# A change to a kernel

A Trainium2 kernel in Tile. Each change is traced through the code before it is run; then its result is given, and at the end why.

## The inputs

From the reference program:

~~~python
D_MODEL = 1024
BATCH = 1
SEQ = 2048
DEPTH = 1
DN_HEADS = 4
DN_HEAD_DIM = 128
DN_WIDTH = DN_HEADS * DN_HEAD_DIM
CONV_WIDTH = 4
CHUNK = 64
SWA_Q_HEADS = 8
SWA_KV_HEADS = 2
SWA_HEAD_DIM = 64
SWA_GROUP = SWA_Q_HEADS // SWA_KV_HEADS
SWA_WIDTH = SWA_Q_HEADS * SWA_HEAD_DIM
SWA_KV_WIDTH = SWA_KV_HEADS * SWA_HEAD_DIM
WINDOW = 128
ROPE_THETA = 500000.0
ROPE_DIM = SWA_HEAD_DIM // 4
N_BRANCH = 2
BRANCH_WIDTH = DN_WIDTH
DEEPNORM_ALPHA = (2.0 * DEPTH) ** 0.25
DEEPNORM_BETA = (8.0 * DEPTH) ** -0.25
LN_EPS = 1e-5
NORM_EPS = 1e-6
IN_SIZES = (DN_WIDTH, DN_WIDTH, DN_WIDTH,
            DN_WIDTH,
            DN_HEADS, DN_HEADS,
            SWA_WIDTH, SWA_KV_WIDTH, SWA_KV_WIDTH,
            SWA_WIDTH,
            D_MODEL, D_MODEL)
IN_COLS = sum(IN_SIZES)
IN_OFFSETS = tuple(int(o) for o in np.cumsum(IN_SIZES)[:-1])
kernel_name = "hybrid_gdn_swa_sink_deepnorm"
_drawn_inputs = setup_inputs
def setup_inputs(seed: int = 0) -> dict:
    key = jax.random.key(seed)
    ks = jax.random.split(key, 11)
    x = jax.random.normal(ks[0], (BATCH, SEQ, D_MODEL), jnp.float32)
    seg_scale = (1.0, 1.0, DEEPNORM_BETA, 1.0, 1.0, 1.0, 1.0, 1.0, DEEPNORM_BETA, 1.0, 1.0, 1.0)
    col_scale = np.concatenate([np.full((n,), sc, np.float32) for n, sc in zip(IN_SIZES, seg_scale)])
    w_in = (jax.random.normal(ks[1], (DEPTH, D_MODEL, IN_COLS), jnp.float32)
            * (D_MODEL ** -0.5) * jnp.asarray(col_scale, jnp.float32))
    conv_w = jax.random.normal(ks[2], (DEPTH, CONV_WIDTH, 3 * DN_WIDTH), jnp.float32) * (CONV_WIDTH ** -0.5)
    a_log = jnp.log(jax.random.uniform(ks[3], (DEPTH, DN_HEADS), jnp.float32, minval=1.0, maxval=16.0))
    dt = jnp.exp(jax.random.uniform(ks[4], (DEPTH, DN_HEADS), jnp.float32,
                                    minval=float(np.log(1e-3)), maxval=float(np.log(1e-1))))
    dt_bias = dt + jnp.log(-jnp.expm1(-dt))
    dn_norm_w = 1.0 + 0.02 * jax.random.normal(ks[5], (DEPTH, DN_HEAD_DIM), jnp.float32)
    sinks = 0.5 * jax.random.normal(ks[6], (DEPTH, SWA_Q_HEADS), jnp.float32)
    w_branch = (jax.random.normal(ks[7], (DEPTH, N_BRANCH, BRANCH_WIDTH, D_MODEL), jnp.float32)
                * (BRANCH_WIDTH ** -0.5) * DEEPNORM_BETA)
    w_out = jax.random.normal(ks[8], (DEPTH, D_MODEL, D_MODEL), jnp.float32) * (D_MODEL ** -0.5) * DEEPNORM_BETA
    ln_g = 1.0 + 0.02 * jax.random.normal(ks[9], (DEPTH, D_MODEL), jnp.float32)
    ln_b = 0.02 * jax.random.normal(ks[10], (DEPTH, D_MODEL), jnp.float32)
    return {"x": x, "w_in": w_in, "conv_w": conv_w, "a_log": a_log, "dt_bias": dt_bias,
            "dn_norm_w": dn_norm_w, "sinks": sinks, "w_branch": w_branch, "w_out": w_out,
            "ln_g": ln_g, "ln_b": ln_b}
def setup_inputs(seed=0):
    import zlib
    import numpy as np
    out = dict(_drawn_inputs(seed))
    spreads = {}
    factors = {'dt_bias': 2.81, 'dn_norm_w': 33.106, 'sinks': 64.0, 'ln_g': 8.12, 'ln_b': 8.323}
    for name, (base, spread) in spreads.items():
        noise = np.random.default_rng([zlib.crc32(name.encode()), seed]).standard_normal(out[name].shape)
        drawn = base * np.exp(spread * noise) if base else spread * noise
        out[name] = jnp.asarray(drawn.astype(out[name].dtype))
    for name, factor in factors.items():
        out[name] = (out[name] * factor).astype(out[name].dtype)
    return out
~~~

## The kernel

This version passes the check below.

~~~python
from contextlib import ExitStack
import numpy as np
import concourse.bass as bass
import concourse.tile as tile
from concourse import mybir
F32 = mybir.dt.float32
F32R = mybir.dt.float32r
AF = mybir.ActivationFunctionType
ALU = mybir.AluOpType
AX = mybir.AxisListType
PSUM = bass.MemoryType.PSUM
DRAM = bass.MemoryType.DRAM
P = 128
D = 1024
KT = D // P
T = 512
NB = T // P
NH = 4
NEG = -1.0e30
ALPHA = 2.0 ** 0.25
C_ID, C_TRI, C_DM = 0, 128, 256
C_BAND = 384
C_COS, C_SIN = 640, 768
C_X0 = 896
C_SEL = 1024
C_N = C_SEL + NH
PE_R, PE_F, PE_T, PE_Q = 216, 218, 109, 45
LAT_INV, LAT_B, LAT_S, LAT_N, LAT_SM = 30000, 2500, 1600, 9000, 7500
P_ALOG, P_DTB, P_DNW, P_SINK, P_CONV = 0, 4, 8, 9, 17
P_N = 17 + 48
G_AT = {n: i for i, n in enumerate(
    [f"h{h}{j}" for h in range(4) for j in range(4)] + [f"q{g}{i}" for g in range(2) for i in range(2)]
    + [f"zb{t}" for t in range(4)] + [f"g{t}" for t in range(16)] + [f"b{t}" for t in range(8)]
    + [f"o{e}{i}" for e in range(4) for i in range(2)])}
def view(t, off, dims):
    return bass.AP(tensor=t.tensor, offset=t.offset + off, ap=[list(t.ap[0])] + dims)
def build(tc, xt, xn, wk, wg, par, lnp, cst, out, seq=2048):
    nc = tc.nc
    NCH = seq // T
    with ExitStack() as ctx:
        pool = lambda name, bufs, **kw: ctx.enter_context(tc.tile_pool(name=name, bufs=bufs, **kw))
        const = pool("const", 1)
        px = pool("px", 4)
        pw = pool("pw", 3)
        ps_ = pool("psg", 17)
        py = pool("py", 1)
        ph = pool("ph", 1)
        pt = pool("pt", 1)
        pa = pool("pa", 2)
        sm = pool("sm", 2)
        mm = pool("mm", 2, space=PSUM)
        pd = pool("pd", 3, space=PSUM)
        pp = pool("pp", 2, space=PSUM)
        pv = pool("pv", 1, space=PSUM)
        dr = pool("dr", 1, space=DRAM)
        ct = const.tile([P, C_SEL], F32, name="ct")
        nc.sync.dma_start(out=ct, in_=cst[:, :C_SEL])
        prm = const.tile([P, P_N], F32, name="par")
        nc.sync.dma_start(out=prm, in_=par)
        ident = ct[:, C_ID:C_ID + P]
        tri = ct[:, C_TRI:C_TRI + P]
        dmask = ct[:, C_DM:C_DM + P]
        x0 = ct[:, C_X0:C_X0 + P].rearrange("p (c i) -> p c i", i=32)
        band = ct[:, C_BAND:C_BAND + 256]
        cos = ct[:, C_COS:C_COS + P].rearrange("p (n e) -> p n e", e=8)
        sin = ct[:, C_SIN:C_SIN + P].rearrange("p (n e) -> p n e", e=8)
        convw = prm[:, P_CONV:P_CONV + 48].rearrange("p (n e) -> p n e", e=4)
        sink = prm[:, P_SINK:P_SINK + 8]
        ones = tri[:, P - 1:P].to_broadcast([P, P])
        mhalf = const.tile([P, 16], F32, name="mhalf")
        nc.vector.memset(mhalf, -0.5)
        nsink = const.tile([P, 8], F32, name="nsink")
        nc.vector.tensor_scalar(nsink, sink, -1.0, None, ALU.mult)
        nea = const.tile([P, NH], F32, name="nea")
        nc.scalar.activation(nea, prm[:, P_ALOG:P_ALOG + 4], AF.Exp)
        nc.vector.tensor_scalar(nea, nea, -1.0, None, ALU.mult)
        dnw = const.tile([P, 1], F32, name="dnw")
        nc.vector.tensor_scalar(dnw, prm[:, P_DNW:P_DNW + 1], 0.5, None, ALU.mult)
        halo = const.tile([P, 12, 3], F32, name="halo")
        nc.vector.memset(halo, 0.0)
        S = const.tile([P, NH, P], F32, name="S")
        nc.vector.memset(S, 0.0)
        vprev = const.tile([P, P], F32, name="vprev")
        kprev = const.tile([P, P], F32, name="kprev")
        scr_m = [dr.tile([16, 1024], F32, name=f"scrm{i}") for i in range(2)]
        scr_p = [dr.tile([16, 1024], F32, name=f"scrp{i}") for i in range(2)]
        selt = const.tile([8, NH], F32, name="selt")
        nc.sync.dma_start(out=selt, in_=cst[:8, C_SEL:C_SEL + NH])
        sel = const.tile([8, NH], F32R, name="sel")
        nc.vector.tensor_copy(sel, selt)
        state = {"n": 0}
        ctx.enter_context(tc.manual_schedule(engines={mybir.EngineType.PE}))
        def split_w(src, width):
            raw = pw.tile([P, 1056], F32, name="w", bufs=2)[:, :width]
            hi = pw.tile([P, 1056], F32R, name="wh")[:, :width]
            lo = pw.tile([P, 1056], F32R, name="wl")[:, :width]
            nc.sync.dma_start(out=raw, in_=src)
            state["n"] += 1
            if state["n"] % 2:
                nc.vector.tensor_copy(hi, raw)
            else:
                nc.scalar.activation(hi, raw, AF.Copy)
            nc.gpsimd.tensor_tensor(lo, raw, hi.bitcast(F32), ALU.subtract)
            return hi, lo
        def next_w(name, k=8):
            return [w.rearrange("p (k c) -> p k c", k=k) for w in split_w(wg[G_AT[name]], 1024)]
        def prods(ps, terms, n=None):
            last = len(terms) - 1
            cost = PE_R * ps.free_size() / 512
            for i, (sh, sl, mh, ml) in enumerate(terms):
                nc.tensor.matmul(ps, sh, mh, start=(i == 0), stop=False)
                nc.tensor.matmul(ps, sh, ml, start=False, stop=False)
                nc.tensor.matmul(ps, sl, mh, start=False, stop=(i == last))
                if cost * 3 * (i % 2 + 1) > 1000 or i == last:
                    yield cost * 3 * (i % 2 + 1)
        def proj_ct(c, name):
            wh, wl = next_w(name)
            c.ps = mm.tile([P, T], F32, name="mm")
            yield from prods(c.ps, [(wh[:, k], wl[:, k], c.xh[k], c.xl[k]) for k in range(KT)])
        def tok(a, b):
            return a[:, b * P:(b + 1) * P]
        def prod_tc(ps, ah, al, b, ww):
            return prods(ps, [(tok(ah[k], b), tok(al[k], b), ww[k // 4][0][:, k % 4], ww[k // 4][1][:, k % 4])
                              for k in range(KT)])
        def load_x(c):
            c.xh, c.xl = [], []
            for kp in range(4):
                raw = pw.tile([P, 1056], F32, name="w", bufs=2)[:, :1024].rearrange("p (k t) -> p k t", k=2)
                nc.sync.dma_start(out=raw, in_=xt[c.i, :, kp])
                hi = px.tile([P, 2, T], F32R, name="xh")
                lo = px.tile([P, 2, T], F32R, name="xl")
                nc.scalar.activation(hi, raw, AF.Copy)
                nc.vector.tensor_tensor(lo, raw, hi.bitcast(F32), ALU.subtract)
                c.xh += [hi[:, 0], hi[:, 1]]
                c.xl += [lo[:, 0], lo[:, 1]]
        def window_kv(c):
            ww = [[w.rearrange("p (k c) -> p k c", k=4) for w in split_w(wk[i], 1056)] for i in range(2)]
            ba = sm.tile([P, NB, 8], F32, name="ba")
            vb = []
            c.kT = pa.tile([P, P + T], F32, name="kT", bufs=1)
            c.vs = [vprev if c.i else None]
            for b in range(NB):
                ps = mm.tile([P, T], F32, name="mm")[:, :264]
                yield from prod_tc(ps, c.xh, c.xl, b, ww)
                if b >= 2:
                    st.finish(f"kT{b - 2}")
                kr = pa.tile([P, 264], F32, name="kr")
                nc.scalar.activation(kr, ps, AF.Copy)
                nc.vector.tensor_copy(ba[:, b], kr[:, 256:264])
                v = pa.tile([P, P], F32, name="vb", bufs=5)
                nc.vector.tensor_copy(v, kr[:, P:2 * P])
                c.vs.append(v)
                rope(nc, sm, kr, 2, cos[:, c.i * NB + b], sin[:, c.i * NB + b])
                st.spawn(f"kT{b}", key_rows(c, b, kr), 2500)
            st.spawn("decay", decays(c, ba), 5000)
        def key_rows(c, b, kr):
            if not b and c.i:
                nc.vector.tensor_copy(c.kT[:, :P], kprev)
            psk = pv.tile([P, P], F32, name="pv")
            nc.tensor.transpose(psk, kr[:, :P], ident)
            nc.scalar.activation(c.kT[:, (b + 1) * P:(b + 2) * P], psk, AF.Copy)
            yield PE_T, 0
        def decays(c, ba):
            c.beta, c.g = gates_small(nc, sm, ba, nea, prm[:, P_DTB:P_DTB + 4])
            flat = lambda a: a.rearrange("p b h -> p (b h)")
            new = lambda name: sm.tile([P, NB, NH], F32, name=name)
            c.nG, c.kd, c.neG, c.eGl = new("nG"), new("kd"), new("neG"), new("eGl")
            psg = pd.tile([P, T], F32, name="pd")
            nc.tensor.matmul(psg[:, :16], tri, flat(c.g), start=True, stop=True)
            nc.tensor.matmul(psg[:, 16:32], ones, flat(c.g), start=True, stop=True)
            G = psg[:, :16].rearrange("p (b h) -> p b h", h=NH)
            gg = sm.tile([P, NB, 2, NH], F32R, name="ghl", bufs=1)
            nc.vector.tensor_copy(gg[:, :, 0], G)
            nc.vector.tensor_tensor(gg[:, :, 1], G, gg[:, :, 0].bitcast(F32), ALU.subtract)
            nc.vector.tensor_scalar(flat(c.nG), psg[:, :16], -1.0, None, ALU.mult)
            nc.vector.tensor_tensor(flat(c.kd), psg[:, 16:32], flat(c.nG), ALU.add)
            nc.scalar.activation(c.kd, c.kd, AF.Exp)
            nc.scalar.activation(c.neG, c.nG, AF.Exp, scale=-1.0)
            nc.vector.tensor_scalar(c.neG, c.neG, -1.0, None, ALU.mult)
            nc.scalar.activation(flat(c.eGl), psg[:, 16:32], AF.Exp)
            yield 2 * 426, 2000
            psr = pd.tile([P, T], F32, name="pd")
            for b in range(NB):
                nc.tensor.transpose(tok(psr, b)[:8], gg[:, b].bitcast(F32).rearrange("p a h -> p (a h)"), ident)
            c.GT = sm.tile([8, T], F32R, name="GT", bufs=1)
            nc.scalar.activation(c.GT, psr[:8], AF.Copy)
            yield 4 * PE_T, 1000
        def conv_silu(c, j, h):
            yield from proj_ct(c, f"h{h}{j}")
            ps = c.ps
            n = j * 4 + h
            acc = ph.tile([P, T], F32, name="acc")
            nc.scalar.activation(acc, ps, AF.Copy, scale=convw[:, n, 3:4])
            for s in range(1, 4):
                w = convw[:, n, 3 - s:4 - s]
                nc.vector.scalar_tensor_tensor(acc[:, s:], ps[:, :T - s], w, acc[:, s:], ALU.mult, ALU.add)
                nc.vector.scalar_tensor_tensor(acc[:, :s], halo[:, n, 3 - s:], w, acc[:, :s], ALU.mult, ALU.add)
            nc.vector.tensor_copy(halo[:, n], ps[:, T - 3:])
            r = ph.tile([P, T], F32, name="qkv"[j], bufs=(1, 2, 1)[j])
            nc.scalar.activation(r, acc, AF.Tanh, scale=0.5)
            nc.vector.scalar_tensor_tensor(r, r, 1.0, acc, ALU.add, ALU.mult)
            c.qkv[j, h] = r.rearrange("p (b t) -> p b t", b=NB)
        def silu2(c, name):
            yield from proj_ct(c, name)
            n = len(c.z)
            if n >= 3:
                st.finish(("gate0", "gate1", "window0", "window0", "gate2")[n - 3])
            r = ph.tile([P, T], F32, name="z", bufs=3)
            nc.scalar.activation(r, c.ps, AF.Tanh, scale=0.5)
            nc.vector.scalar_tensor_tensor(r, r, 1.0, c.ps, ALU.add, ALU.mult)
            c.z[name] = r
        t4 = lambda name, bufs=1: pt.tile([P, NB, P], F32, name=name, bufs=bufs)
        p4 = lambda: pd.tile([P, NB, P], F32, name="pd")
        junk = sm.tile([P, P], F32, name="junk", bufs=1)
        bc = lambda a: a.unsqueeze(2).to_broadcast([P, NB, P])
        def heads_in(c, h):
            for j in (1, 2, 0):
                if h and j != 1:
                    st.finish(f"{'q v'[j]}done{h - 1}")
                elif h > 1:
                    st.finish(f"delta{h - 2}")
                yield from conv_silu(c, j, h)
            st.spawn(f"delta{h}", delta(c, h), 4500)
        def delta(c, h):
            yield from st.until("decay")
            if h:
                yield from st.until(f"seq{h - 1}")
            q4, k4, v4 = (c.qkv[j, h] for j in range(3))
            psK = p4()
            ksum = sm.tile([P, NB], F32, name="ksum")
            qsum = sm.tile([P, NB], F32, name="qsum")
            ktl = t4("ktl", 2)
            for b in range(NB):
                nc.tensor.transpose(psK[:, b], k4[:, b], ident)
            for b in range(NB):
                nc.scalar.activation(junk, psK[:, b], AF.Square, accum_out=ksum[:, b:b + 1])
            nc.vector.tensor_tensor(ktl, psK, c.kd[:, :, h:h + 1].to_broadcast([P, NB, P]), ALU.mult)
            nc.vector.tensor_scalar(ksum, ksum, 4.0e-6, None, ALU.add)
            nci = sm.tile([P, NB], F32, name="nci")
            nc.vector.reciprocal(nci, ksum)
            cc = sm.tile([P, NB], F32, name="cc")
            nc.vector.tensor_tensor(cc, nci, c.beta[:, :, h], ALU.mult)
            nc.vector.tensor_scalar(nci, cc, -1.0, None, ALU.mult)
            yield 4 * PE_T, LAT_B
            psR = p4()
            nc.tensor.matmul(psR, sel[:, h:h + 1].to_broadcast([8, P]), c.GT, start=True, stop=True)
            dt = t4("dt", 2)
            for b in range(NB):
                nc.vector.scalar_tensor_tensor(dt[:, b], psR[:, b], c.nG[:, b, h:h + 1], dmask, ALU.add, ALU.add)
            nc.scalar.activation(dt, dt, AF.Exp)
            qd = t4("qd", 2)
            nc.scalar.activation(qd, psR, AF.Exp)
            nc.gpsimd.tensor_tensor(qd, qd, q4, ALU.mult)
            yield PE_R, LAT_B
            psKK = p4()
            for b in range(NB):
                nc.tensor.matmul(psKK[:, b], k4[:, b], k4[:, b], start=True, stop=True)
            m2 = t4("m2")
            for b in range(NB):
                nc.vector.scalar_tensor_tensor(m2[:, b], psKK[:, b], nci[:, b:b + 1], dt[:, b], ALU.mult, ALU.mult)
            t0 = st.now
            yield 4 * PE_F, LAT_B
            sm_, sp_ = scr_m[h % 2], scr_p[h % 2]
            at = lambda t, off, dims: bass.AP(tensor=t.tensor, offset=t.offset + off, ap=dims)
            for i in range(4):
                bi = slice(32 * i, 32 * i + 32)
                nc.sync.dma_start(out=at(sm_, 1024 * i, [[32, 32], [4096, NB], [1, 32]]), in_=m2[bi, :, bi])
            su = pt.tile([P, 1024], F32, name="su")
            nc.sync.dma_start(out=su, in_=at(sm_, 0, [[1024, 16], [0, 8], [1, 1024]]))
            xi = pt.tile([P, 4, 32], F32, name="xi")
            small_inverse(nc, pt.tile([P, 4, 32], F32, name="xt"), su, xi, x0)
            nc.sync.dma_start(out=at(sp_, 0, [[P, P], [1, P]]), in_=xi.rearrange("p c i -> p (c i)"))
            p_ = pt.tile([P, NB, 64], F32, name="p_")
            nc.gpsimd.memset(p_[:32, :, 32:], 0.0)
            for i in range(4):
                nc.sync.dma_start(out=p_[32 * i:32 * i + 32, :, 32 * (i % 2):32 * (i % 2) + 32],
                                  in_=at(sp_, 1024 * i, [[32, 32], [4096, NB], [1, 32]]))
            psQ = p4()
            for b in range(NB):
                nc.tensor.transpose(psQ[:, b], q4[:, b], ident)
            for b in range(NB):
                nc.scalar.activation(junk, psQ[:, b], AF.Square, accum_out=qsum[:, b:b + 1])
            yield 4 * PE_T, LAT_B
            psKQ = p4()
            for b in range(NB):
                nc.tensor.matmul(psKQ[:, b], k4[:, b], q4[:, b], start=True, stop=True)
            nc.vector.tensor_tensor(dt, psKQ, dt, ALU.mult)
            st.done.add(f"qdone{h}")
            yield 4 * PE_F, LAT_B
            if h:
                yield from st.until(f"gate{h - 1}")
            psV = p4()
            for b in range(NB):
                nc.tensor.transpose(psV[:, b], v4[:, b], ident)
            rr = sm.tile([P, NB], F32, name="rr")
            rsqrt(nc, sm, rr, ksum, mhalf)
            nc.vector.scalar_tensor_tensor(rr, rr, 0.5, ksum, ALU.mult, ALU.mult)
            vt = t4("vt")
            nc.vector.tensor_tensor(vt, psV, bc(rr), ALU.mult)
            st.done.add(f"vdone{h}")
            q_ = t4("q_")
            nc.gpsimd.memset(q_, 0.0)
            yield 4 * PE_T, max(LAT_B, t0 + LAT_INV - st.now)
            for i in range(4):
                bi = slice(32 * i, 32 * i + 32)
                nc.vector.transpose(q_[bi, :, bi], p_[bi, :, 32 * (i % 2):32 * (i % 2) + 32])
            copy = (lambda o, i: nc.scalar.activation(o, i, AF.Copy), nc.vector.tensor_copy)
            lo, hi = [slice(64 * s, 64 * s + 32) for s in range(2)], [slice(64 * s + 32, 64 * s + 64) for s in range(2)]
            x_ = pt.tile([P, NB, 64], F32, name="x_")
            ps = [p4() for s in range(2)]
            for b in range(NB):
                for s in range(2):
                    nc.tensor.matmul(ps[s][hi[s], b, :32], m2[lo[s], b, hi[s]], p_[lo[s], b, :32], start=True, stop=True)
            for s in range(2):
                copy[s](x_[hi[s], :, :32], ps[s][hi[s], :, :32])
            yield 8 * PE_Q, LAT_B
            ps = [p4() for s in range(2)]
            for b in range(NB):
                for s in range(2):
                    nc.tensor.matmul(ps[s][lo[s], b, :32], x_[hi[s], b, :32], q_[hi[s], b, hi[s]], start=True, stop=True)
            for b in range(NB):
                nc.tensor.matmul(ps[0][hi[0], b, :32], q_[hi[0], b, hi[0]], x_[hi[0], b, :32], start=True, stop=True)
            copy[0](p_[hi[0], :, :32], ps[0][hi[0], :, :32])
            for s in range(2):
                copy[1 - s](q_[lo[s], :, hi[s]], ps[s][lo[s], :, :32])
            yield 12 * PE_Q, LAT_B
            ps = p4()
            for b in range(NB):
                nc.tensor.matmul(ps[64:, b, :64], m2[:64, b, 64:], p_[:64, b], start=True, stop=True)
            copy[0](x_[64:], ps[64:, :, :64])
            yield 4 * PE_T, LAT_B
            ps = p4()
            for b in range(NB):
                nc.tensor.matmul(ps[:64, b, :64], x_[64:, b], q_[64:, b, 64:], start=True, stop=True)
            copy[1](q_[:64, :, 64:], ps[:64, :, :64])
            yield 4 * PE_T, LAT_B
            st.done.add(f"seq{h}")
            psO = p4()
            for b in range(NB):
                psS = pd.tile([P, 3, P], F32, name="pd")
                nc.tensor.matmul(psS[:, 0], k4[:, b], S[:, h], start=True, stop=True)
                bt = sm.tile([P, P], F32, name="bt")
                nc.vector.scalar_tensor_tensor(bt, psS[:, 0], c.neG[:, b, h:h + 1], vt[:, b], ALU.mult, ALU.add)
                yield PE_F, LAT_S
                nc.tensor.matmul(psS[:, 1], q_[:, b], bt, start=True, stop=True)
                wc = sm.tile([P, P], F32, name="wc")
                nc.vector.tensor_scalar(wc, psS[:, 1], cc[:, b:b + 1], None, ALU.mult)
                nc.tensor.matmul(psO[:, b], qd[:, b], S[:, h], start=True, stop=False)
                yield 2 * PE_F, LAT_S
                nc.tensor.matmul(psS[:, 2], ktl[:, b], wc, start=True, stop=True)
                nc.vector.scalar_tensor_tensor(S[:, h], S[:, h], c.eGl[:, b, h:h + 1], psS[:, 2], ALU.mult, ALU.add)
                nc.tensor.matmul(psO[:, b], dt[:, b], wc, start=False, stop=True)
                yield 2 * PE_F, LAT_S
            osum = sm.tile([P, NB], F32, name="osum")
            for b in range(NB):
                nc.scalar.activation(junk, psO[:, b], AF.Square, accum_out=osum[:, b:b + 1])
            nc.vector.tensor_scalar(qsum, qsum, 4.0e-6, 128.0e-6, ALU.add, ALU.mult)
            nc.vector.scalar_tensor_tensor(osum, osum, 1.0 / P, qsum, ALU.mult, ALU.add)
            ro = sm.tile([P, NB], F32, name="ro")
            rsqrt(nc, sm, ro, osum, mhalf)
            on = t4("vt")
            nc.vector.tensor_tensor(on, psO, bc(ro), ALU.mult)
            st.spawn(f"gate{h}", delta_gate(c, h, on), LAT_N)
        def delta_gate(c, h, on):
            while f"h{h}3" not in c.z:
                yield 0, 1000
            z2 = c.z[f"h{h}3"]
            if not h:
                c.yAh = py.tile([P, 4, T], F32R, name="yAh")
                c.yAl = py.tile([P, 4, T], F32R, name="yAl")
            psY = p4()
            for b in range(NB):
                nc.tensor.transpose(psY[:, b], on[:, b], ident)
            y = on.rearrange("p b t -> p (b t)")
            nc.vector.scalar_tensor_tensor(y, psY.rearrange("p b t -> p (b t)"), dnw, z2, ALU.mult, ALU.mult)
            nc.scalar.activation(c.yAh[:, h], y, AF.Copy)
            nc.gpsimd.tensor_tensor(c.yAl[:, h], y, c.yAh[:, h].bitcast(F32), ALU.subtract)
            yield 4 * PE_T, 0
        def window_q(c, gp):
            if gp:
                st.finish("window0")
            c.qT = pa.tile([P, NB, 2, P], F32, name="qT", bufs=1)
            ww = [next_w(f"q{gp}{i}", 4) for i in range(2)]
            for bp in range(2):
                ps = mm.tile([P, T], F32, name="mm")
                for b2 in range(2):
                    yield from prod_tc(ps[:, 256 * b2:256 * b2 + 256], c.xh, c.xl, bp * 2 + b2, ww)
                for b2 in range(2):
                    b = bp * 2 + b2
                    if b >= 2:
                        st.finish(f"qT{b - 2}")
                    qr = pa.tile([P, 264], F32, name="kr")
                    nc.scalar.activation(qr[:, :256], ps[:, 256 * b2:256 * b2 + 256], AF.Copy)
                    rope(nc, sm, qr, 4, cos[:, c.i * NB + b], sin[:, c.i * NB + b])
                    st.spawn(f"qT{b}", query_rows(c, b, qr), 3000)
            for g in range(2):
                yield from silu2(c, f"zb{2 * gp + g}")
            st.spawn(f"window{gp}", attend(c, gp), 1500)
        def query_rows(c, b, qr):
            pst = pv.tile([P, 2, P], F32, name="pv")
            for g in range(2):
                nc.tensor.transpose(pst[:, g], tok(qr, g), ident)
            nc.scalar.activation(c.qT[:, b], pst, AF.Copy)
            yield 2 * PE_T, 0
        def attend(c, gp):
            for b in range(NB):
                yield from st.until(f"qT{b}")
            if not gp:
                c.yBh = py.tile([P, 4, T], F32R, name="yBh")
                c.yBl = py.tile([P, 4, T], F32R, name="yBl")
            zb = [c.z[f"zb{2 * gp + g}"] for g in range(2)]
            for b in range(NB):
                k0 = 0 if c.i or b else P
                nk = 256 - k0
                kbs = [1] if k0 else [0, 1]
                psc = [pp.tile([P, 2, 256], F32, name="pp") for _ in range(2)]
                for g in range(2):
                    for v in range(2):
                        vs_ = slice(64 * v, 64 * v + 64)
                        nc.tensor.matmul(psc[v][:, g, k0:], c.qT[vs_, b, g], c.kT[vs_, b * P + k0:b * P + 256], start=True, stop=True)
                ss = []
                for v in range(2):
                    sk = slice(4 * v + 2 * gp, 4 * v + 2 * gp + 2)
                    s = pa.tile([P, 2, 256], F32, name="s")
                    mx = sm.tile([P, 2], F32, name="mx")
                    for g in range(2):
                        nc.vector.tensor_tensor_reduce(s[:, g, k0:], psc[v][:, g, k0:], band[:, k0:], 1.0, 2 * NEG,
                                                       ALU.add, ALU.max, mx[:, g:g + 1])
                    nm = sm.tile([P, 2], F32, name="nm")
                    nc.vector.scalar_tensor_tensor(nm, mx, -0.125, nsink[:, sk], ALU.mult, ALU.min)
                    es = sm.tile([P, 2], F32, name="es")
                    nc.vector.tensor_tensor(es, nm, sink[:, sk], ALU.add)
                    nc.scalar.activation(es, es, AF.Exp)
                    su = sm.tile([P, 2], F32, name="sum")
                    for g in range(2):
                        nc.scalar.activation(s[:, g, k0:], s[:, g, k0:], AF.Exp, bias=nm[:, g:g + 1], scale=0.125,
                                             accum_out=su[:, g:g + 1])
                    nc.vector.tensor_tensor(su, su, es, ALU.add)
                    nc.vector.tensor_scalar(su, su, 2.0, None, ALU.mult)
                    nc.vector.reciprocal(su, su)
                    nc.vector.tensor_tensor(s[:, :, k0:], s[:, :, k0:], su.unsqueeze(2).to_broadcast([P, 2, nk]), ALU.mult)
                    ss.append(s)
                yield 4 * 2 * PE_F, LAT_SM
                pTs = []
                for v in range(2):
                    psp = pp.tile([P, 2, 2, P], F32, name="pp")
                    for kb in kbs:
                        for g in range(2):
                            nc.tensor.transpose(psp[:, kb, g], ss[v][:, g, P * kb:P * kb + P], ident)
                    pT = pa.tile([P, 2, 2, P], F32, name="pT")
                    nc.scalar.activation(pT[:, kbs[0]:], psp[:, kbs[0]:], AF.Copy)
                    pTs.append(pT)
                    yield 4 * PE_T, 1000 if v == 0 else 2000
                psY = pv.tile([P, 2, P], F32, name="pv")
                for kb in kbs:
                    for v in range(2):
                        nc.tensor.matmul(psY[64 * v:64 * v + 64], c.vs[b + kb][:, 64 * v:64 * v + 64], pTs[v][:, kb],
                                         start=(kb == kbs[0]), stop=(kb == 1))
                y = sm.tile([P, 2, P], F32, name="yb", bufs=1)
                bs = slice(b * P, (b + 1) * P)
                for g in range(2):
                    nc.vector.tensor_tensor(y[:, g], psY[:, g], zb[g][:, bs], ALU.mult)
                gs = slice(2 * gp, 2 * gp + 2)
                nc.scalar.activation(c.yBh[:, gs, bs], y, AF.Copy)
                nc.gpsimd.tensor_tensor(c.yBl[:, gs, bs], y, c.yBh[:, gs, bs].bitcast(F32), ALU.subtract)
                yield 4 * 2 * PE_F, 500
            if gp and c.i + 1 < NCH:
                nc.vector.tensor_copy(kprev, c.kT[:, T:])
                nc.vector.tensor_copy(vprev, c.vs[4])
        def gate(c, i):
            yield from proj_ct(c, f"g{i}")
            t = ps_.tile([P, T], F32, name="s")
            nc.scalar.activation(t, c.ps, AF.Tanh, scale=0.5)
            c.sg[i] = t
        def branch(c, d):
            wh, wl = next_w(f"b{d}")
            psA = mm.tile([P, T], F32, name="mm")
            yield from prods(psA, [(wh[:, k], wl[:, k], c.yAh[:, k], c.yAl[:, k]) for k in range(4)])
            psB = mm.tile([P, T], F32, name="mm")
            yield from prods(psB, [(wh[:, 4 + k], wl[:, 4 + k], c.yBh[:, k], c.yBl[:, k]) for k in range(4)])
            a, b = c.sg[d], c.sg[8 + d]
            nc.vector.scalar_tensor_tensor(a, a, 1.0, psA, ALU.add, ALU.mult)
            nc.vector.scalar_tensor_tensor(b, b, 1.0, psB, ALU.add, ALU.mult)
            nc.vector.tensor_tensor(a, a, b, ALU.add)
            hi = ps_.tile([P, T], F32R, name="s")
            nc.scalar.activation(hi, a, AF.Copy)
            lo = ps_.tile([P, T], F32R, name="s")
            nc.gpsimd.tensor_tensor(lo, a, hi.bitcast(F32), ALU.subtract)
            c.mh.append(hi)
            c.ml.append(lo)
        def project(c, eg):
            if not eg:
                c.ra = [py.tile([P, 2, D], F32, name=n) for n in ("yBh", "yBl")]
            ww = [next_w(f"o{eg}{i}", 4) for i in range(2)]
            es = slice(256 * eg, 256 * eg + 256)
            for bp in range(2):
                xr = pa.tile([P, 2, 256], F32, name="s")
                t0 = c.i * T + bp * 256
                nc.sync.dma_start(out=xr, in_=xn[t0:t0 + 256, es].rearrange("(b p) e -> p b e", p=P))
                ps = mm.tile([P, 2, 256], F32, name="mm")
                for b2 in range(2):
                    yield from prod_tc(ps[:, b2], c.mh, c.ml, bp * 2 + b2, ww)
                nc.vector.scalar_tensor_tensor(c.ra[bp][:, :, es], xr, 2.0 * ALPHA, ps, ALU.mult, ALU.add)
        def layer_norm(c):
            last = c.i == NCH - 1
            if last:
                lg = py.tile([P, 2, D], F32, name="yAh")
                nc.sync.dma_start(out=lg, in_=bass.AP(tensor=lnp.tensor, offset=lnp.offset, ap=[[0, P], [D, 2], [1, D]]))
            for b in range(NB):
                r = c.ra[b // 2][:, b % 2]
                bst = sm.tile([P, 2, 6], F32, name="st")
                for i in range(2):
                    nc.vector.bn_stats(bst[:, i], r[:, 512 * i:512 * i + 512])
                mv = sm.tile([P, 2], F32, name="mv")
                nc.vector.bn_aggr(mv, bst)
                va = sm.tile([P, 1], F32, name="va")
                nc.vector.tensor_scalar(va, mv[:, 1:2], 4.0e-5, None, ALU.add)
                rs = sm.tile([P, 1], F32, name="rs")
                rsqrt(nc, sm, rs, va, mhalf)
                nm = sm.tile([P, 1], F32, name="lnm")
                nc.vector.scalar_tensor_tensor(nm, mv[:, 0:1], -1.0, rs, ALU.mult, ALU.mult)
                nc.scalar.activation(r, r, AF.Identity, scale=rs, bias=nm)
                if last:
                    nc.vector.tensor_tensor(r, r, lg[:, 0], ALU.mult)
                    (nc.vector if b % 2 else nc.gpsimd).tensor_tensor(r, r, lg[:, 1], ALU.add)
                    nc.sync.dma_start(out=out[c.i * T + b * P:c.i * T + (b + 1) * P], in_=r)
            if last:
                return
            for eg in range(4):
                es = slice(256 * eg, 256 * eg + 256)
                lg = pa.tile([P, 2, 256], F32, name="s")
                nc.sync.dma_start(out=lg, in_=bass.AP(tensor=lnp.tensor, offset=lnp.offset + 256 * eg, ap=[[0, P], [D, 2], [1, 256]]))
                for bp in range(2):
                    r = c.ra[bp][:, :, es]
                    nc.gpsimd.tensor_tensor(r, r, lg[:, 0:1].to_broadcast([P, 2, 256]), ALU.mult)
                    nc.gpsimd.tensor_tensor(r, r, lg[:, 1:2].to_broadcast([P, 2, 256]), ALU.add)
            for bp in range(2):
                t0 = c.i * T + bp * 256
                nc.sync.dma_start(out=out[t0:t0 + 256].rearrange("(b p) e -> p b e", p=P), in_=c.ra[bp])
        class Chunk:
            pass
        st = Order()
        prev = None
        for i in range(NCH):
            c = Chunk()
            c.i, c.sg, c.mh, c.ml, c.qkv, c.z = i, {}, [], [], {}, {}
            st.done.clear()
            load_x(c)
            gates = lambda a, b: [gate(c, g) for g in range(a, b)]
            z = lambda h: [silu2(c, f"h{h}3")]
            st.dense([window_kv(c), heads_in(c, 0)])
            if prev:
                st.dense([project(prev, e) for e in range(4)])
                layer_norm(prev)
                n = [0, 4, 8, 10]
            else:
                st.dense(gates(0, 4))
                n = [4, 8, 12, 12]
            st.dense(z(0) + [heads_in(c, 1)] + gates(n[0], n[1]) + z(1) + [heads_in(c, 2)] + gates(n[1], n[2])
                     + [window_q(c, 0)] + z(2) + [heads_in(c, 3)] + gates(n[2], n[3]) + [window_q(c, 1)] + z(3)
                     + gates(n[3], 16))
            for name in ("gate0", "gate1", "gate2", "gate3", "window0", "window1"):
                st.finish(name)
            st.dense([branch(c, d) for d in range(KT)])
            prev = c
        st.dense([project(prev, e) for e in range(4)])
        layer_norm(prev)
class Order:
    def __init__(self):
        self.now, self.tasks, self.done = 0.0, [], set()
    def spawn(self, name, task, after):
        self.done.discard(name)
        self.tasks.append([self.now + after, name, task])
    def step(self, t):
        try:
            dur, lat = next(t[2])
        except StopIteration:
            self.done.add(t[1])
            self.tasks.remove(t)
            return
        self.now += dur
        t[0] = self.now + lat
    def run(self):
        while ready := [t for t in self.tasks if t[0] <= self.now]:
            self.step(ready[0])
    def until(self, name):
        while name not in self.done:
            yield 0, 500
    def finish(self, name):
        while name not in self.done:
            self.run()
            if name not in self.done:
                self.now = min(t[0] for t in self.tasks)
    def dense(self, tasks):
        for t in tasks:
            for dur in t:
                self.now += dur
                self.run()
def rsqrt(nc, sm, r, a, mhalf):
    n = a.shape[1]
    nc.gpsimd.tensor_tensor(r, a, mhalf[:, :n], ALU.pow)
    t = sm.tile([P, n], F32, name=f"rsq{n}")
    nc.vector.tensor_tensor(t, r, r, ALU.mult)
    nc.vector.scalar_tensor_tensor(t, t, -0.5, a, ALU.mult, ALU.mult)
    nc.vector.scalar_tensor_tensor(r, t, 1.5, r, ALU.add, ALU.mult)
def rope(nc, sm, a, heads, cos, sin):
    s = d = a[:, :64 * heads].rearrange("p (h e) -> p h e", e=64)
    t1, t2 = s[:, :, 0:8], s[:, :, 8:16]
    cb = cos.unsqueeze(1).to_broadcast([P, heads, 8])
    sb = sin.unsqueeze(1).to_broadcast([P, heads, 8])
    a = sm.tile([P, 4, heads, 8], F32, name=f"rope{heads}", bufs=1)
    nc.vector.tensor_tensor(a[:, 0], t1, cb, ALU.mult)
    nc.vector.tensor_tensor(a[:, 1], t2, sb, ALU.mult)
    nc.vector.tensor_tensor(a[:, 2], t2, cb, ALU.mult)
    nc.vector.tensor_tensor(a[:, 3], t1, sb, ALU.mult)
    nc.vector.tensor_tensor(d[:, :, 0:8], a[:, 0], a[:, 1], ALU.subtract)
    nc.vector.tensor_tensor(d[:, :, 8:16], a[:, 2], a[:, 3], ALU.add)
def gates_small(nc, sm, ba, nea, dtb):
    new = lambda name: sm.tile([P, NB, NH], F32, name=name)
    beta = new("beta")
    nc.vector.tensor_scalar(beta, ba[:, :, 0:4], -80.0, -1.0, ALU.max, ALU.mult)
    nc.scalar.activation(beta, beta, AF.Exp)
    nc.vector.tensor_scalar(beta, beta, 1.0, None, ALU.add)
    nc.vector.reciprocal(beta, beta)
    z, u, s, w, g = new("gz"), new("gu"), new("gs"), new("gw"), new("gg")
    nc.vector.tensor_tensor(z, ba[:, :, 4:8], dtb.unsqueeze(1).to_broadcast([P, NB, NH]), ALU.add)
    nc.vector.scalar_tensor_tensor(u, z, -1.0, z, ALU.mult, ALU.min)
    nc.vector.tensor_scalar(u, u, -87.0, None, ALU.max)
    nc.scalar.activation(u, u, AF.Exp)
    nc.vector.tensor_scalar(s, u, 2.0, None, ALU.add)
    nc.vector.reciprocal(s, s)
    nc.vector.tensor_tensor(s, s, u, ALU.mult)
    nc.vector.tensor_tensor(w, s, s, ALU.mult)
    nc.vector.tensor_scalar(g, w, 1.0 / 19.0, None, ALU.mult)
    for n in range(8, 0, -1):
        nc.vector.scalar_tensor_tensor(g, g, 1.0 / (2 * n + 1), w, ALU.add, ALU.mult)
    nc.vector.scalar_tensor_tensor(g, g, 1.0, s, ALU.add, ALU.mult)
    nc.vector.tensor_scalar(z, z, 0.0, None, ALU.max)
    nc.vector.scalar_tensor_tensor(g, g, 2.0, z, ALU.mult, ALU.add)
    nc.vector.tensor_tensor(g, g, nea.unsqueeze(1).to_broadcast([P, NB, NH]), ALU.mult)
    return beta, g
def small_inverse(nc, t, su, xi, x0):
    nc.gpsimd.memset(view(su, 0, [[33, 32]]), 1.0)
    nc.vector.tensor_copy(xi, x0)
    for i in range(30, -1, -1):
        n = 32 - i
        nc.vector.tensor_tensor(t[:, :, :n], view(su, 33 * i, [[0, 4], [1, n]]), xi[:, :, i:], ALU.mult)
        nc.vector.tensor_reduce(xi[:, :, i], t[:, :, :n], AX.X, ALU.add)
def tables(seq):
    c = np.zeros((P, C_N), np.float32)
    i = np.arange(P)
    c[:, C_ID:C_ID + P] = np.eye(P)
    c[:, C_TRI:C_TRI + P] = i[:, None] <= i[None, :]
    c[:, C_DM:C_DM + P] = np.where(i[:, None] <= i[None, :], 0.0, NEG)
    c[:, C_X0:C_X0 + P] = (i[:, None, None] % 8 * 4 + np.arange(4)[:, None] == np.arange(32)).reshape(P, P)
    for h in range(NH):
        c[[h, NH + h], C_SEL + h] = 1.0
    dist = i[:, None] + P - np.arange(256)[None, :]
    c[:, C_BAND:C_BAND + 256] = np.where((dist >= 0) & (dist < P), 0.0, NEG)
    freq = np.float32(500000.0) ** (-np.arange(0, 16, 2, dtype=np.float32) / np.float32(16))
    ang = np.arange(seq, dtype=np.float32)[:, None] * freq[None, :].astype(np.float32)
    for off, f in ((C_COS, np.cos), (C_SIN, np.sin)):
        t = f(ang).astype(np.float32).reshape(seq // P, P, 8).transpose(1, 0, 2).reshape(P, -1)
        c[:, off:off + t.shape[1]] = t
    return c
def pack(x, w_in, conv_w, a_log, dt_bias, dn_norm_w, sinks, w_branch, w_out, ln_g, ln_b):
    x, w = np.asarray(x)[0], np.asarray(w_in)[0]
    wb, wo = np.asarray(w_branch)[0], np.asarray(w_out)[0]
    seq = x.shape[0]
    col = np.arange(w.shape[1])
    xt = x.T.reshape(4, 2, P, seq // T, T).transpose(3, 2, 0, 1, 4)
    tall = lambda a: a.reshape(a.shape[0] // P, P, a.shape[1]).transpose(1, 0, 2)
    one = lambda a: tall(a).reshape(P, -1)
    halves = lambda a: [one(a[:512]), one(a[512:])]
    pair = (np.arange(2)[None, :, None] * 256 + np.arange(4)[:, None, None] * 64 + np.arange(64)).reshape(-1)
    kv = w[:, np.concatenate([col[2568:2824], col[2048:2056]])]
    wk = np.stack(halves(kv))
    g = {}
    for h in range(NH):
        for j in range(4):
            g[f"h{h}{j}"] = one(w[:, j * 512 + h * P:j * 512 + h * P + P])
    for gp in range(2):
        g[f"q{gp}0"], g[f"q{gp}1"] = halves(w[:, 2056 + pair[256 * gp:256 * gp + 256]])
    for t in range(4):
        g[f"zb{t}"] = one(w[:, 2824 + pair[P * t:P * t + P]])
    for t in range(16):
        g[f"g{t}"] = one(w[:, 3336 + P * t:3336 + P * t + P])
    wbp = np.concatenate([wb[0], wb[1][pair]])
    for t in range(KT):
        g[f"b{t}"] = one(wbp[:, P * t:P * t + P])
    for e in range(4):
        g[f"o{e}0"], g[f"o{e}1"] = halves(wo[:, 256 * e:256 * e + 256])
    g = [g[name] for name in G_AT]
    par = np.zeros((P, P_N), np.float32)
    par[:, P_ALOG:P_ALOG + 4] = np.asarray(a_log)[0]
    par[:, P_DTB:P_DTB + 4] = np.asarray(dt_bias)[0]
    par[:, P_DNW] = np.asarray(dn_norm_w)[0]
    par[:, P_SINK:P_SINK + 8] = np.asarray(sinks)[0]
    par[:, P_CONV:] = np.asarray(conv_w)[0].reshape(4, 12, P).transpose(2, 1, 0).reshape(P, -1)
    lnp = np.concatenate([np.asarray(ln_g), np.asarray(ln_b)])
    arrays = {"xt": xt, "xn": x, "wk": wk, "wg": np.stack(g), "par": par, "lnp": lnp, "cst": tables(seq)}
    return {k: np.ascontiguousarray(v) for k, v in arrays.items()}
def kernel(**inputs):
    import concourse.bacc as bacc
    from concourse.bass_utils import run_bass_kernel_spmd
    arrays = pack(**inputs)
    seq = arrays["xn"].shape[0]
    nc = bacc.Bacc("TRN2", target_bir_lowering=False, num_devices=1)
    args = [nc.dram_tensor(f"in_{k}", a.shape, mybir.dt.from_np(a.dtype), kind="ExternalInput").ap() for k, a in arrays.items()]
    out = nc.dram_tensor("out", (seq, D), F32, kind="ExternalOutput").ap()
    with tile.TileContext(nc) as tc:
        build(tc, *args, out, seq)
    r = run_bass_kernel_spmd(nc, [{f"in_{k}": a for k, a in arrays.items()}], core_ids=[0])
    return r.results[0]["out"][None]
~~~

## The check

Each version is built for the chip and then run in the instruction-level simulator with its race detector on. The run must end, and the outputs must be finite and agree with the reference within bounds. A version can fail by a data race, a semaphore race, a deadlock, NaN or inf, wrong values, a read of memory that it has not written, or a refusal by the build. The simulator fills memory that was never written with NaN and refuses most reads of bytes that still belong to an earlier tile. Tile gives a tile its slot at its first write; tiles of one tag take their slots in the order in which the code first writes them, while other ready work may be reordered; a deadlock over slots is found when the kernel is built. The race detector takes semaphore waits and drains, with what follows from them, as order. Queue order serves between TensorE's matmuls and transposes, except in the row-tile case below; on another engine it does not order a compute instruction's write after an earlier compute instruction's read, whatever the distance. It also counts as data races, when nothing orders them, two engines on one PSUM bank and 32-partition quadrant, reads included; two matmuls from different row tiles of one tiling mode into one bank and quadrant; and two Pool instructions in which different Q7 cores both read or both write the same 16 partitions, the cores being counted from each operand's start partition. A wait on an engine's compute instruction covers its earlier compute instructions. Most reads of SBUF or PSUM bytes last written under another tensor's name are refused, padding included.

## Change 1, to the kernel above

~~~diff
--- before.py
+++ after.py
@@ -25,7 +25,7 @@
 C_SEL = 1024
 C_N = C_SEL + NH
 PE_R, PE_F, PE_T, PE_Q = 216, 218, 109, 45
-LAT_INV, LAT_B, LAT_S, LAT_N, LAT_SM = 30000, 2500, 1600, 9000, 7500
+LAT_INV, LAT_B, LAT_S, LAT_N, LAT_SM, LAT_D, LAT_M = 36000, 3000, 2300, 9000, 9000, 5500, 9000
 P_ALOG, P_DTB, P_DNW, P_SINK, P_CONV = 0, 4, 8, 9, 17
 P_N = 17 + 48
 G_AT = {n: i for i, n in enumerate(
@@ -42,7 +42,7 @@
         const = pool("const", 1)
         px = pool("px", 4)
         pw = pool("pw", 3)
-        ps_ = pool("psg", 17)
+        ps_ = pool("psg", 8)
         py = pool("py", 1)
         ph = pool("ph", 1)
         pt = pool("pt", 1)
@@ -53,14 +53,13 @@
         pp = pool("pp", 2, space=PSUM)
         pv = pool("pv", 1, space=PSUM)
         dr = pool("dr", 1, space=DRAM)
-        ct = const.tile([P, C_SEL], F32, name="ct")
-        nc.sync.dma_start(out=ct, in_=cst[:, :C_SEL])
+        ct = const.tile([P, C_X0], F32, name="ct")
+        nc.sync.dma_start(out=ct, in_=cst[:, :C_X0])
         prm = const.tile([P, P_N], F32, name="par")
         nc.sync.dma_start(out=prm, in_=par)
         ident = ct[:, C_ID:C_ID + P]
         tri = ct[:, C_TRI:C_TRI + P]
         dmask = ct[:, C_DM:C_DM + P]
-        x0 = ct[:, C_X0:C_X0 + P].rearrange("p (c i) -> p c i", i=32)
         band = ct[:, C_BAND:C_BAND + 256]
         cos = ct[:, C_COS:C_COS + P].rearrange("p (n e) -> p n e", e=8)
         sin = ct[:, C_SIN:C_SIN + P].rearrange("p (n e) -> p n e", e=8)
@@ -211,21 +210,25 @@
             c.z[name] = r
         t4 = lambda name, bufs=1: pt.tile([P, NB, P], F32, name=name, bufs=bufs)
         p4 = lambda: pd.tile([P, NB, P], F32, name="pd")
-        junk = sm.tile([P, P], F32, name="junk", bufs=1)
+        junk = sm.tile([P, P], mybir.dt.bfloat16, name="junk", bufs=1)
         bc = lambda a: a.unsqueeze(2).to_broadcast([P, NB, P])
         def heads_in(c, h):
-            for j in (1, 2, 0):
+            for j in (1, 0, 2):
                 if h and j != 1:
                     st.finish(f"{'q v'[j]}done{h - 1}")
                 elif h > 1:
-                    st.finish(f"delta{h - 2}")
+                    st.finish(f"back{h - 2}")
                 yield from conv_silu(c, j, h)
-            st.spawn(f"delta{h}", delta(c, h), 4500)
-        def delta(c, h):
+                if j == 0:
+                    st.spawn(f"front{h}", front(c, h), 4500)
+        at = lambda t, off, dims: bass.AP(tensor=t.tensor, offset=t.offset + off, ap=dims)
+        def front(c, h):
             yield from st.until("decay")
             if h:
-                yield from st.until(f"seq{h - 1}")
-            q4, k4, v4 = (c.qkv[j, h] for j in range(3))
+                yield from st.until(f"front{h - 1}")
+            if h > 1:
+                yield from st.until(f"gate{h - 2}")
+            q4, k4 = (c.qkv[j, h] for j in range(2))
             psK = p4()
             ksum = sm.tile([P, NB], F32, name="ksum")
             qsum = sm.tile([P, NB], F32, name="qsum")
@@ -255,40 +258,49 @@
             psKK = p4()
             for b in range(NB):
                 nc.tensor.matmul(psKK[:, b], k4[:, b], k4[:, b], start=True, stop=True)
-            m2 = t4("m2")
+            m2 = t4("m2", 2)
             for b in range(NB):
                 nc.vector.scalar_tensor_tensor(m2[:, b], psKK[:, b], nci[:, b:b + 1], dt[:, b], ALU.mult, ALU.mult)
             t0 = st.now
             yield 4 * PE_F, LAT_B
-            sm_, sp_ = scr_m[h % 2], scr_p[h % 2]
-            at = lambda t, off, dims: bass.AP(tensor=t.tensor, offset=t.offset + off, ap=dims)
+            sm_ = scr_m[h % 2]
             for i in range(4):
                 bi = slice(32 * i, 32 * i + 32)
                 nc.sync.dma_start(out=at(sm_, 1024 * i, [[32, 32], [4096, NB], [1, 32]]), in_=m2[bi, :, bi])
             su = pt.tile([P, 1024], F32, name="su")
             nc.sync.dma_start(out=su, in_=at(sm_, 0, [[1024, 16], [0, 8], [1, 1024]]))
-            xi = pt.tile([P, 4, 32], F32, name="xi")
-            small_inverse(nc, pt.tile([P, 4, 32], F32, name="xt"), su, xi, x0)
-            nc.sync.dma_start(out=at(sp_, 0, [[P, P], [1, P]]), in_=xi.rearrange("p c i -> p (c i)"))
+            xi = pt.tile([P, P], F32, name="xi")
+            nc.sync.dma_start(out=xi, in_=cst[:, C_X0:C_X0 + P])
+            st.spawn(f"inverse{h}", inverse(h, su, xi), LAT_M)
+            psQ = p4()
+            for b in range(NB):
+                nc.tensor.transpose(psQ[:, b], q4[:, b], ident)
+            for b in range(NB):
+                nc.scalar.activation(junk, psQ[:, b], AF.Square, accum_out=qsum[:, b:b + 1])
+            yield 4 * PE_T, LAT_B
+            psKQ = p4()
+            for b in range(NB):
+                nc.tensor.matmul(psKQ[:, b], k4[:, b], q4[:, b], start=True, stop=True)
+            nc.vector.tensor_tensor(dt, psKQ, dt, ALU.mult)
+            st.done.add(f"qdone{h}")
+            st.spawn(f"back{h}", back(c, h, k4, ktl, qd, dt, m2, cc, ksum, qsum), max(LAT_B, t0 + LAT_INV - st.now))
+            yield 4 * PE_F, 0
+        def inverse(h, su, xi):
+            small_inverse(tc, pt.tile([P, 256], F32, name="xt"), su, xi.rearrange("p (c i) -> p c i", i=32))
+            nc.sync.dma_start(out=at(scr_p[h % 2], 0, [[P, P], [1, P]]), in_=xi)
+            yield 0, 0
+        def back(c, h, k4, ktl, qd, dt, m2, cc, ksum, qsum):
+            if h:
+                yield from st.until(f"gate{h - 1}")
+            yield from st.until(f"front{h}")
             p_ = pt.tile([P, NB, 64], F32, name="p_")
             nc.gpsimd.memset(p_[:32, :, 32:], 0.0)
             for i in range(4):
                 nc.sync.dma_start(out=p_[32 * i:32 * i + 32, :, 32 * (i % 2):32 * (i % 2) + 32],
-                                  in_=at(sp_, 1024 * i, [[32, 32], [4096, NB], [1, 32]]))
-            psQ = p4()
-            for b in range(NB):
-                nc.tensor.transpose(psQ[:, b], q4[:, b], ident)
-            for b in range(NB):
-                nc.scalar.activation(junk, psQ[:, b], AF.Square, accum_out=qsum[:, b:b + 1])
-            yield 4 * PE_T, LAT_B
-            psKQ = p4()
-            for b in range(NB):
-                nc.tensor.matmul(psKQ[:, b], k4[:, b], q4[:, b], start=True, stop=True)
-            nc.vector.tensor_tensor(dt, psKQ, dt, ALU.mult)
-            st.done.add(f"qdone{h}")
-            yield 4 * PE_F, LAT_B
-            if h:
-                yield from st.until(f"gate{h - 1}")
+                                  in_=at(scr_p[h % 2], 1024 * i, [[32, 32], [4096, NB], [1, 32]]))
+            while (2, h) not in c.qkv:
+                yield 0, 1000
+            v4 = c.qkv[2, h]
             psV = p4()
             for b in range(NB):
                 nc.tensor.transpose(psV[:, b], v4[:, b], ident)
@@ -300,10 +312,10 @@
             st.done.add(f"vdone{h}")
             q_ = t4("q_")
             nc.gpsimd.memset(q_, 0.0)
-            yield 4 * PE_T, max(LAT_B, t0 + LAT_INV - st.now)
+            yield 4 * PE_T, LAT_D
             for i in range(4):
                 bi = slice(32 * i, 32 * i + 32)
-                nc.vector.transpose(q_[bi, :, bi], p_[bi, :, 32 * (i % 2):32 * (i % 2) + 32])
+                tc.keep_in_program_order(nc.vector.transpose(q_[bi, :, bi], p_[bi, :, 32 * (i % 2):32 * (i % 2) + 32]))
             copy = (lambda o, i: nc.scalar.activation(o, i, AF.Copy), nc.vector.tensor_copy)
             lo, hi = [slice(64 * s, 64 * s + 32) for s in range(2)], [slice(64 * s + 32, 64 * s + 64) for s in range(2)]
             x_ = pt.tile([P, NB, 64], F32, name="x_")
@@ -334,7 +346,6 @@
                 nc.tensor.matmul(ps[:64, b, :64], x_[64:, b], q_[64:, b, 64:], start=True, stop=True)
             copy[1](q_[:64, :, 64:], ps[:64, :, :64])
             yield 4 * PE_T, LAT_B
-            st.done.add(f"seq{h}")
             psO = p4()
             for b in range(NB):
                 psS = pd.tile([P, 3, P], F32, name="pd")
@@ -469,7 +480,7 @@
                 nc.vector.tensor_copy(vprev, c.vs[4])
         def gate(c, i):
             yield from proj_ct(c, f"g{i}")
-            t = ps_.tile([P, T], F32, name="s")
+            t = ps_.tile([P, T], F32, name="sa" if i < KT else "sb")
             nc.scalar.activation(t, c.ps, AF.Tanh, scale=0.5)
             c.sg[i] = t
         def branch(c, d):
@@ -481,11 +492,11 @@
             a, b = c.sg[d], c.sg[8 + d]
             nc.vector.scalar_tensor_tensor(a, a, 1.0, psA, ALU.add, ALU.mult)
             nc.vector.scalar_tensor_tensor(b, b, 1.0, psB, ALU.add, ALU.mult)
-            nc.vector.tensor_tensor(a, a, b, ALU.add)
-            hi = ps_.tile([P, T], F32R, name="s")
-            nc.scalar.activation(hi, a, AF.Copy)
-            lo = ps_.tile([P, T], F32R, name="s")
-            nc.gpsimd.tensor_tensor(lo, a, hi.bitcast(F32), ALU.subtract)
+            nc.vector.tensor_tensor(b, a, b, ALU.add)
+            hi = ps_.tile([P, T], F32R, name="sa")
+            nc.scalar.activation(hi, b, AF.Copy)
+            lo = ps_.tile([P, T], F32R, name="sb")
+            nc.gpsimd.tensor_tensor(lo, b, hi.bitcast(F32), ALU.subtract)
             c.mh.append(hi)
             c.ml.append(lo)
         def project(c, eg):
@@ -639,13 +650,23 @@
     nc.vector.scalar_tensor_tensor(g, g, 2.0, z, ALU.mult, ALU.add)
     nc.vector.tensor_tensor(g, g, nea.unsqueeze(1).to_broadcast([P, NB, NH]), ALU.mult)
     return beta, g
-def small_inverse(nc, t, su, xi, x0):
-    nc.gpsimd.memset(view(su, 0, [[33, 32]]), 1.0)
-    nc.vector.tensor_copy(xi, x0)
-    for i in range(30, -1, -1):
+def small_inverse(tc, t, su, xi):
+    rows = su.rearrange("p (m r k) -> p m r k", r=2, k=32)
+    tm = t.rearrange("p (m k) -> p m k", k=32)
+    nc = tc.nc
+    tc.keep_in_program_order(nc.vector.memset(view(su, 33, [[66, 16]]), 0.0))
+    for m in range(0, 16, 8):
+        ms = slice(m, m + 8)
+        nc.vector.tensor_tensor(tm, rows[:, ms, 1], view(su, 66 * m + 1, [[66, 8], [0, 32]]), ALU.mult)
+        nc.vector.tensor_tensor(rows[:, ms, 0], rows[:, ms, 0], tm, ALU.add)
+    nc.vector.memset(view(su, 0, [[33, 32]]), 1.0)
+    tx = t.rearrange("p (c r k) -> p c r k", r=2, k=32)
+    for i in range(30, -1, -2):
         n = 32 - i
-        nc.vector.tensor_tensor(t[:, :, :n], view(su, 33 * i, [[0, 4], [1, n]]), xi[:, :, i:], ALU.mult)
-        nc.vector.tensor_reduce(xi[:, :, i], t[:, :, :n], AX.X, ALU.add)
+        u = view(su, 33 * i, [[0, 4], [32, 2], [1, n]])
+        x = view(xi, i, [[32, 4], [0, 2], [1, n]])
+        nc.vector.tensor_tensor(tx[:, :, :, :n], u, x, ALU.mult)
+        nc.vector.tensor_reduce(xi[:, :, i:i + 2], tx[:, :, :, :n], AX.X, ALU.add)
 def tables(seq):
     c = np.zeros((P, C_N), np.float32)
     i = np.arange(P)
~~~

### Trace

1. The diff in order.
   - The latency constants grow, and `LAT_D` and `LAT_M` are new.
   - `psg` goes from 17 buffers to 8.
   - `ct` shrinks to `C_X0` = 896 columns, and the `x0` view goes.
   - `junk` becomes bf16.
   - `heads_in` runs k, q, v and spawns `front`. `delta` is split into `front`, `inverse` and `back`, and `m2` gets 2 buffers.
   - `xi` is loaded by DMA from `cst`, and `xt` becomes [P, 256].
   - The transposes into `q_` are wrapped in `tc.keep_in_program_order`, and `seq{h}` goes.
   - `gate` uses tags "sa" and "sb". `branch` sums into `b`, with `hi` in "sa" and `lo` in "sb".
   - `small_inverse` is rewritten to solve two rows per trip.

2. Constants: does anything still read `ct` past column 896? `sin` covers 768 to 895, and `sel` comes from `selt`, loaded separately from `cst[:8, C_SEL:C_SEL + NH]`. Only the removed `x0` used 896 to 1023, and `xi` now gets those columns straight from `cst`. Closed.

3. Space per partition: `psg` goes from 17 × 2048 to 2 × 8 × 2048 bytes, −2048. `m2` adds 2048, `xt` adds 512, `ct` drops 512 and `junk` drops 256. The net is −256 bytes, so nothing grows.

4. `junk` in bf16: does it lower the precision of a sum? The sums go to `accum_out=ksum[:, b:b + 1]`, `qsum` and `osum`, which are F32 tiles, and `junk` is never read. The Trainium skill's ScalarE tables page says the accumulator output adds the fp32 results. Closed.

5. `small_inverse`: the offsets `view(su, 33, [[66, 16]])` are 33, 99, ..., the diagonals of rows 1, 3, ..., set to 0. For m = 0, `tm` is row 1 times element 1, which is row 0 column 1. For m = 15, the element is 991, which is row 30 column 31.
   - Adding `tm` to row 2m folds row 2m+1 in. Column 2m+1 keeps its own value, since the odd diagonal is 0, and everything below the diagonal is 0 through `dmask`.
   - The diagonals are then set to 1.
   - At i = 30, n = 2, rows 30 and 31 are read from column 30. Row 31 contributes 0 and 1. Row 30 contributes 1 and M[30,31] against the initial unit entry.
   - At i = 16, n = 16, solved entries 18 to 31 enter through the folded row. At i = 0, n = 32.
   - This equals the old recurrence. `tx` is 4 × 2 × 32 = 256 elements and fits `xt`. Both inputs are SBUF operands starting at partition 0 on VectorE. Closed.

6. Does `back` read `scr_p` before `inverse` writes it? No `until` names `inverse{h}`, so list times decide. `inverse` is due at now1 + 9000, with now1 about t0 + 3900. `back` is due no sooner than t0 + 36000. Dense pieces advance the clock by little more than 1 µs, and `run` takes the earliest spawned ready task first. `inverse` is therefore emitted first, and its DMA write precedes the reads in program order.

7. `su` and `xi` have one buffer: can `front` h+1 write `su` before `inverse` h is emitted? `front` h+1 waits for `front{h}`, which ends past now1 + 3000, then passes three yields of 3000. It reaches `su` past now1 + 12000, after now1 + 9000. Closed.

8. The pairs `ktl`, `dt`, `qd`, `m2`, `cc`, `ksum` and `qsum` have 2 buffers. For h = 2, `front` runs `st.until(f"gate{h - 2}")`, and gate0 is spawned only at the end of `back` 0. The third user therefore comes after the first user's last read. `k` has 2 buffers and waits for `back{h - 2}`.

9. Do the new waits close a cycle in the Order class? At heads_in(c, 3), `vdone2` needs `back` 2, which needs gate1, which needs z "h13", emitted before heads 2. `qdone2` needs `front` 2, which needs gate0 and z "h03". All of those were emitted earlier. `v4` is polled by `while (2, h) not in c.qkv`, and conv for v of head 0 needs no wait. Closed.

10. PSUM tag "pd", 3 banks: `back` holds psO and one psS across yields. `front` uses one p4 and emits its readers in the same step, and the two-tile steps of `back` precede psO. Three banks serve, since backs are serial through `gate{h - 1}`.

11. Tags "sa" and "sb", 8 slots each. `gate` writes `name="sa" if i < KT else "sb"` with KT = 8. g0 to g7 fill all eight "sa" slots, and g8 to g15 fill all eight "sb" slots. The last dense call ends with `gates(n[3], 16)`, so all sixteen are written before any `branch`. The tiles stay needed because `branch` d reads `c.sg[d]` and `c.sg[8 + d]`.

12. `branch` 0, "sa": `nc.vector.tensor_tensor(b, a, b, ALU.add)` is the last access of a (g0). Its slot frees, and `hi`, the ninth "sa" tile, takes it. `nc.scalar.activation(hi, b, AF.Copy)` reads only b, so this tag moves on.

13. `branch` 0, "sb": `lo` is the ninth "sb" tile, and its first write is `nc.gpsimd.tensor_tensor(lo, b, hi.bitcast(F32), ALU.subtract)`. Could a slot be free? The eight slots hold g8 to g15. g8 is b itself, and this same instruction reads it, so g8 is released only after `lo` is written. The instruction would have to finish before it can get its destination.

14. Could another "sb" slot free first? g9 is last read by the `lo` of branch 1. That `lo` is a later first write of the same tag and cannot pass `lo` of branch 0. The same holds for g10 to g15, up to branch 7. No earlier "sb" tile exists in chunk 0, since `lo` is the only other user of the tag. The cycle is closed on every schedule.

15. Against the old code: one tag had 17 slots, 16 gates plus one spare. `hi` took the spare, and the add into `a` freed b's slot for `lo`. The old count worked exactly. The new one has no spare, and the sum now sits in the very tile whose slot `lo` needs.

16. Left over: the definition of `tc.keep_in_program_order` is not printed, so no fault can be laid to it.

17. Weighing: the inverse, the split tasks, the banks and the space close by their lines. The one fault is the wait of `lo` on its own input's slot in tag "sb", met at branch 0 of chunk 0, independent of data and schedule. The forecast is that slot allocation finds no progress and the build reports a deadlock before any value is computed.

Verdict before the run: it deadlocks (chance of passing: 3 in 100).

### Result

The version deadlocked.

~~~text
DeadlockException: Deadlock detected!
Tile xi_5020 (needed by I-5021, InstDMACopy from kernel.py::273) is waiting for a slot of tag 'xi' (without tag= or offset=, a tile's tag is its name) of pool 'pt' (bufs=1); all of that tag's slots are held by xi_4647.
Tile p__5463 (needed by I-5464, InstMemset from kernel.py::297) is waiting for a slot of tag 'p_' (without tag= or offset=, a tile's tag is its name) of pool 'pt' (bufs=1); all of that tag's slots are held by p__4979.
Tile q__5483 (needed by I-5484, InstMemset from kernel.py::314) is waiting for a slot of tag 'q_' (without tag= or offset=, a tile's tag is its name) of pool 'pt' (bufs=1); all of that tag's slots are held by q__4999.
Tile s_4309 (needed by I-4310, InstDMACopy from kernel.py::510) is waiting for a slot of tag 's' (without tag= or offset=, a tile's tag is its name) of pool 'pa' (bufs=2); all of that tag's slots are held by s_4193, s_4245.
Tile sb_3503 (needed by I-3504, InstTensorTensor from kernel.py::499) is waiting for a slot of tag 'sb' (without tag= or offset=, a tile's tag is its name) of pool 'psg' (bufs=8); all of that tag's slots are held by sb_1558, sb_1630, sb_1678, sb_1758, sb_3084, sb_3185, sb_3225, sb_3280.
Tile kT_8036 (needed by I-8136, InstTensorCopy from kernel.py::157) is waiting for a slot of tag 'kT' (without tag= or offset=, a tile's tag is its name) of pool 'pa' (bufs=1); all of that tag's slots are held by kT_3815.
Tile wh_4304 (needed by I-4307, InstTensorCopy from kernel.py::99) is waiting for a slot of tag 'wh' (without tag= or offset=, a tile's tag is its name) of pool 'pw' (bufs=3); all of that tag's slots are held by wh_4182, wh_4188, wh_4298.
Tile w_4430 (needed by I-4433, InstDMACopy from kernel.py::96) is waiting for a slot of tag 'w' (without tag= or offset=, a tile's tag is its name) of pool 'pw' (bufs=2); all of that tag's slots are held by w_4303, w_4424.
[cut]
~~~

## Trying a fix

Steps 13 and 14 found it: `sb_3503` is `lo`, I-3504 its Pool subtract, and the eight listed holders are g8 to g15. The other printed waits likely follow; the list is cut. The sum needs storage outside both tags, and `acc` is idle here.

~~~diff
--- before.py
+++ after.py
@@ -493,9 +493,10 @@
             nc.vector.scalar_tensor_tensor(a, a, 1.0, psA, ALU.add, ALU.mult)
             nc.vector.scalar_tensor_tensor(b, b, 1.0, psB, ALU.add, ALU.mult)
-            nc.vector.tensor_tensor(b, a, b, ALU.add)
+            y = ph.tile([P, T], F32, name="acc")
+            nc.vector.tensor_tensor(y, a, b, ALU.add)
             hi = ps_.tile([P, T], F32R, name="sa")
-            nc.scalar.activation(hi, b, AF.Copy)
+            nc.scalar.activation(hi, y, AF.Copy)
             lo = ps_.tile([P, T], F32R, name="sb")
-            nc.gpsimd.tensor_tensor(lo, b, hi.bitcast(F32), ALU.subtract)
+            nc.gpsimd.tensor_tensor(lo, y, hi.bitcast(F32), ALU.subtract)
             c.mh.append(hi)
             c.ml.append(lo)
~~~

The add becomes the last access of both gates, so `hi` and `lo` get their freed slots. `acc` keeps one 2048-byte buffer: each branch waits for the previous `lo`, and the next chunk's convolutions are emitted after all branches. Space and values stay unchanged. The remaining risk is a fault in the inverse or the split tasks that the deadlock hid, including the unprinted `tc.keep_in_program_order`. Chance of passing: 85 in 100.

The patched version passed the check.

The run confirms that taking the sum out of "sb" cures the deadlock and that the kept lines pass; the patched version was not run on a chip. "The sum needs storage outside both tags" overstates: a ninth "sb" slot would also break this wait, though its space was not tried. The patch adds an order: with one `acc` buffer, each branch's add waits for the previous `lo`.

## Why change 1 failed

The rule comes from the stated check: a tile gets its slot at its first write, and the tiles of one tag are first written in the order of the code. An instruction that first writes a tile while reading the last tile that could free a slot of that tag therefore never starts.

Before the change, a 17th slot served `hi`, and the add into `a` freed the slot of `b` for `lo`.

On a chip. The build stops while the instructions are being ordered, so no program exists and nothing reaches a chip.

The trace in hindsight. The forecast was right. Steps 13 and 14 decided it and hold: `lo` waits for a slot that its own input keeps, and no other holder can leave earlier. Step 1 overstates one point, since `LAT_N` stays at 9000 while the other old latency constants grow. In step 3 "nothing grows" holds for the total only, since `m2` and `xt` grow. In step 11 the call that ends with `gates(n[3], 16)` is the last dense call before the branches, not the last of all; the order drawn from it holds. Step 16 left `tc.keep_in_program_order` open; the patched version keeps those lines and passes, so they are not a fault under this check. The lines of steps 5 to 10 (folded solve, `inverse` before `back`, buffers, banks) are also unchanged there and pass. No second fault showed.

To carry over. When a pool tag is split, its spare slot is cut, or a result moves to a tile of another tag, check for each first write whether the instruction reads a tile that holds a slot of that same tag, and whether another holder can be released without waiting for that write.
